# A change to a kernel

A Trainium2 kernel in raw Bass. Each change is traced through the code before it is run; then its result is given, and at the end why.

## The inputs

From the reference program:

~~~python
D_MODEL = 1024
BATCH = 1
SEQ = 256
DEPTH = 2
GRID_W = 64
CTX_LEN = 256
N_EVEN = (DEPTH + 1) // 2
N_ODD = DEPTH // 2
N_MOD = 6
FNET_GROUPS = 4
FNET_GROUP_DIM = 128
FNET_WIDTH = FNET_GROUPS * FNET_GROUP_DIM
NA_HEADS = 8
NA_HEAD_DIM = 64
NA_WIDTH = NA_HEADS * NA_HEAD_DIM
NA_KH_MAX = 8
NA_KW = 16
EVEN_IN_WIDTH = FNET_WIDTH + 3 * NA_WIDTH
EVEN_MIX_WIDTH = FNET_WIDTH + NA_WIDTH
GQA_Q_HEADS = 12
GQA_KV_HEADS = 3
GQA_HEAD_DIM = 64
GQA_Q_WIDTH = GQA_Q_HEADS * GQA_HEAD_DIM
GQA_KV_WIDTH = GQA_KV_HEADS * GQA_HEAD_DIM
Q_BLOCK = 128
ROPE_THETA = 10000.0
S5_GROUPS = 16
S5_GROUP_DIM = 16
S5_WIDTH = S5_GROUPS * S5_GROUP_DIM
S5_STATE = 64
S5_DT_MIN = 0.001
S5_DT_MAX = 0.1
ODD_IN_WIDTH = GQA_Q_WIDTH + 2 * GQA_KV_WIDTH + S5_WIDTH
ODD_MIX_WIDTH = GQA_Q_WIDTH + S5_WIDTH
D_FF_DENSE = 2816
N_EXPERTS = 8
TOP_K = 2
D_FF_EXPERT = 3584
EPS = 1e-6
NEG_INF = -1e30
kernel_name = 'hybrid_fourier_natten_gqa_s5_moe_dit'
~~~

The reference program's inputs, by name, type and shape:

~~~text
x: float32 [1, 256, 1024]
c: float32 [1, 1024]
ctx: float32 [1, 256, 1024]
c_ctx: float32 [1024]
ev_mod_w: float32 [1, 1024, 6144]
ev_mod_b: float32 [1, 6144]
ev_norm_mix: float32 [1, 1024]
ev_norm_ffn: float32 [1, 1024]
ev_w_in: float32 [1, 1024, 2048]
ev_q_gain: float32 [1, 64]
ev_k_gain: float32 [1, 64]
ev_rpb: float32 [1, 8, 15, 31]
ev_w_out: float32 [1, 1024, 1024]
ev_ffn_w1: float32 [1, 1024, 2816]
ev_ffn_w3: float32 [1, 1024, 2816]
ev_ffn_w2: float32 [1, 2816, 1024]
od_mod_w: float32 [1, 1024, 6144]
od_mod_b: float32 [1, 6144]
od_norm_mix: float32 [1, 1024]
od_norm_ffn: float32 [1, 1024]
od_w_in: float32 [1, 1024, 1408]
od_q_gain: float32 [1, 64]
od_k_gain: float32 [1, 64]
od_s5_a_re: float32 [1, 2, 16, 64]
od_s5_a_im: float32 [1, 2, 16, 64]
od_s5_log_step: float32 [1, 2, 16]
od_s5_b_re: float32 [1, 2, 16, 64, 16]
od_s5_b_im: float32 [1, 2, 16, 64, 16]
od_s5_c_re: float32 [1, 2, 16, 16, 64]
od_s5_c_im: float32 [1, 2, 16, 16, 64]
od_s5_d: float32 [1, 256]
od_s5_glu_w: float32 [1, 256, 256]
od_s5_glu_b: float32 [1, 256]
od_w_out: float32 [1, 1024, 1024]
od_router_w: float32 [1, 1024, 8]
od_router_b: float32 [1, 8]
od_exp_w1: float32 [1, 8, 1024, 3584]
od_exp_w3: float32 [1, 8, 1024, 3584]
od_exp_w2: float32 [1, 8, 3584, 1024]
~~~

## The kernel

This version passes the check below. Parts that the changes do not touch are left out, as marked.

~~~python
from contextlib import ExitStack
import numpy as np
import concourse.bass as bass
from concourse import mybir
F32 = mybir.dt.float32
F32R = mybir.dt.float32r
I32 = mybir.dt.int32
ALU = mybir.AluOpType
ACT = mybir.ActivationFunctionType
AX = mybir.AxisListType.X
P = 128
D = 1024
DC = D // P
SEQ = CTX = 256
GRID_W = 64
LAT_TILES, TILES = SEQ // P, (SEQ + CTX) // P
TOK = SEQ + CTX
# ... lines 18 to 30 left out
RING, HALVES, HALF = 3, 6, 2048
FG = [6, 6, 6, 4]
IN_COLS = [(1152, 256), (0, 512), (512, 256), (768, 384)]
UP_SLOTS, DOWN_SLOTS = FC // 2, 2 * len(FG)
# ... lines 35 to 40 left out
S_OUT_E, S_FFN = 28, 30
S_IN_O = S_FFN + UP_SLOTS + DOWN_SLOTS
# ... lines 43 to 49 left out
F_UNITS = 2 * (UP_SLOTS + DOWN_SLOTS)
PASSES = ((0, 0), (0, 1), (1, 0))
RES_FFN = 8 * len(FG)
# ... lines 53 to 96 left out
def build(nc, a, out):
    ctx = ExitStack()
    with ctx:
# ... lines 100 to 103 left out
        bank = [ctx.enter_context(nc.psum_tensor(f"bank{i}", [P, 512], F32)) for i in range(8)]
# ... lines 105 to 112 left out
        X = sb("X", [P, TILES, D])
# ... lines 114 to 119 left out
        with ExitStack() as dense:
# ... lines 121 to 125 left out
            hTr = ffn("hTr", [P, 2, DC, TOK], F32R)
            gTr = ffn("gTr", [P, 2, max(FG), TOK], F32R)
# ... lines 128 to 142 left out
        ss = sb("ss", [P, TILES])
        rstd = sb("rstd", [P, TILES])
# ... lines 145 to 155 left out
        xn = B[:, 0:TILES * D].rearrange("p (t d) -> p t d", t=TILES)
        hn = B[:, 0:4 * TOK * 4].rearrange("p (n t c) -> p n t c", n=4, t=TILES)
# ... lines 158 to 172 left out
        kn = B[:, 1536:3072].rearrange("p (t h b d) -> p t h b d", t=TILES, h=KVH, b=2)
        vn = B[:, 3072:3840].rearrange("p (t c) -> p t c", t=TILES)
        un = B[:, 3840:4864].rearrange("p (t c) -> p t c", t=TILES)
# ... lines 176 to 224 left out
        split_hi, split_lo, unit_done = sem("split_hi"), sem("split_lo"), sem("unit_done")
# ... lines 226 to 244 left out
        ffn_tail = sem("ffn_tail")
        up_silu, g_full, g_hi, g_lo = sem("up_silu"), sem("g_full"), sem("g_hi"), sem("g_lo")
        ht_hi, ht_lo = sem("ht_hi"), sem("ht_lo")
# ... lines 248 to 274 left out
        def part(i, h, n=HALF):
            return (WR if i == 0 else rest)[:, h % HALVES, 0:n]
# ... lines 277 to 282 left out
        for q, ks in enumerate(FG):
            for n in range(sum(FG[:q]) // 2, sum(FG[:q + 1]) // 2):
                F_SLOTS.append(("up", n))
                F_ORDER += [("up", n, m) for m in range(2)]
            for d in range(2):
                F_SLOTS.append(("down", q, d))
                F_ORDER += [("down", q, d, kh) for kh in range(2)]
        def read(i):
# ... lines 291 to 293 left out
            if i < S_FFN:
                return res_psum, 7 + i - S_OUT_E
            if i < S_IN_O:
                return unit_done, 2 * (i - S_FFN + 1)
# ... lines 298 to 300 left out
        IN_JOBS = [(n, t) for n in range(4) for t in range(LAT_TILES if n in (1, 2) else TILES)]
        ATTN_E = 2 * NA_HEADS
        def unit_width(g):
            what = F_ORDER[g]
            return HALF if what[0] == "up" else FG[what[1]] // 2 * 512
# ... lines 306 to 332 left out
        def _(sp):
# ... lines 334 to 339 left out
            for i, (what, n) in enumerate(EARLY):
# ... lines 341 to 343 left out
            for j, what in enumerate(F_SLOTS):
                if what[0] == "up":
                    load(S_FFN + j, a["ffn_up"][what[1]])
                else:
                    load(S_FFN + j, a["ffn_down"][2 * what[1] + what[2]], FG[what[1]] // 2 * 512)
            for n in range(3):
                load(S_IN_O + n, a["od_in"][n], IN_COLS[n][1] * DC // 2)
            sp.wait_ge(unit_done, F_UNITS)
# ... lines 352 to 374 left out
            def expert_half(e, n, u, wait):
                h = (2 * S_MOE + u) % HALVES
                if wait:
                    sp.wait_ge(unit_done, F_UNITS + E_UNITS * n + u - HALVES + 1)
                    sp.sem_inc(halves_reused, 1)
# ... lines 380 to 403 left out
        def _(pe):
# ... lines 405 to 465 left out
            def qk_turn_even():
                for j in range(8):
# ... lines 468 to 472 left out
                    for t in range(TILES):
# ... lines 474 to 497 left out
                        mm.then_inc(four_b, 1)
            def attention(steps, j0):
                n = len(steps)
                for r in range(n + 2):
                    if r < n:
                        q, k, keys = steps[r][0:3]
                        i = 2 * (j0 + r)
                        if i >= 2:
                            pe.wait_ge(exp_done, i - 1)
                        for h in range(2):
                            pe.matmul(bank[(i + h) % 3][:, 0:keys], q[h], k[h], start=True, stop=True).then_inc(scores[h], 1)
                        if steps is EVEN_STEPS:
                            if r == 0:
                                pe.wait_ge(four_o, 8)
                            modulation(LATE + r, (0, 1))
                    if r >= 2:
                        pe_pv(steps[r - 2], j0 + r - 2)
                    if 1 <= r <= n:
                        for h in range(2):
                            i = 2 * (j0 + r - 1) + h
                            pe.wait_ge(prob_ready, i + 1)
                            if i >= 2:
                                pe.wait_ge(pt_ready, i - 1)
                            for c in range(steps[r - 1][2] // P):
                                mm = pe.transpose(bank[3 + i % 2][:, c * P:(c + 1) * P],
                                                  prob[:, i % 3, c * P:(c + 1) * P], ident)
                            mm.then_inc(prob_turned, 1)
                        if steps is EVEN_STEPS:
                            modulation_turn(LATE + r - 1)
                    if steps is ODD_STEPS:
                        s5_step(r)
            def pe_pv(step, k):
                keys, v = step[2:4]
                pe.wait_ge(pt_ready, 2 * k + 2)
                if k >= 1:
                    pe.wait_ge(o_ready, k)
                o = bank[5][:, P * (k % 2):P * (k % 2) + P]
                for c in range(keys // P):
                    for h in range(2):
                        mm = pe.matmul(o[HALVES2[h], :], v[h][c], pT[:, k % 2, h, c * P:(c + 1) * P],
                                       start=(c == 0), stop=(c == keys // P - 1))
                        if c == keys // P - 1:
                            mm.then_inc(o_psum, 1)
            def gate_row(q, x):
                layer, m, streams = GATES[q]
                s, half = divmod(x, 2)
                k = 2 * sum(GATES[i][2] for i in range(q)) + x
                if k >= 1:
                    pe.wait_ge(gate_ready, k)
                else:
                    pe.wait_ge(four_o, 8)
                for j in range(4):
                    c = m + 4 * half + j
                    mm = pe.matmul(bank[7][:, j * P:(j + 1) * P], mod[layer][:, c, s:s + 1].to_broadcast([P, P]), ident,
                                   start=True, stop=True)
                mm.then_inc(gate_psum, 1)
            def w_out(slot0, tiles, oTv, r0, gate):
                for b in range(2 * tiles):
                    t, half = divmod(b, 2)
                    if t == 0:
                        wait_slot(pe, slot0 + half)
                    w = slot(slot0 + half).rearrange("p (k n) -> p k n", k=DC)
                    if slot0 == S_OUT_E and b == 3:
                        pe.wait_ge(mod_ready, 1)
                    if b >= 4:
                        pe.wait_ge(res_gated, r0 + b - 3)
                    for c in range(DC):
                        mm = pe.matmul(bank[3 + b % 4][:, :], oTv[:, c, t * P:(t + 1) * P],
                                       w[:, c, :], start=(c == 0), stop=(c == DC - 1))
                    mm.then_inc(res_psum, 1)
                    if b < tiles:
                        gate_row(gate, b)
            def dense_swiglu(r0):
                for u, what in enumerate(F_ORDER):
                    pe.wait_ge(split_lo, u + 1)
                    if what[0] == "up":
                        n, m = what[1:]
                        w = [part(i, 2 * S_FFN + u).rearrange("p (k n) -> p k n", k=DC) for i in range(2)]
                        if n:
                            pe.wait_ge(up_silu if m == 0 else g_full, 2 * n)
# ... lines 578 to 587 stand in the diff
                                                   stop=(c == DC - 1 and x == 2))
                    else:
                        q, d, kh = what[1:]
                        k0, ks = sum(FG[:q]), FG[q] // 2
                        w = [part(i, 2 * S_FFN + u, ks * 512).rearrange("p (k n) -> p k n", k=ks) for i in range(2)]
                        if kh == 0:
                            if d == 0 and q:
                                pe.wait_ge(res_gated, r0 + 8 * q - 4)
                            if d == 0 and q == 0:
# ... lines 597 to 612 stand in the diff
                            for t in range(TILES):
                                for x, (i, j) in enumerate(PASSES):
                                    mm = pe.matmul(bank[t + (4 if d == 0 else 0)][:, :],
                                                   gTr[:, i, c, t * P:(t + 1) * P], w[j][:, k, :],
                                                   start=(c == 0 and x == 0), stop=(c == FG[q] - 1 and x == 2))
                    mm.then_inc(unit_done, 1)
                    if u < 4:
                        gate_row(1, u)
            pe.wait_ge(cond_ready, 1)
            pe.wait_ge(cst_landed, 16)
            for s in range(4):
                modulation(s, (0, 1))
                if s:
                    modulation_turn(s - 1)
            modulation_turn(3)
            norm_turn(0)
            w_in_even()
            qk_turn_even()
            fourier()
            pe.wait_ge(qk_act, 4)
            pe.wait_ge(qk_dve, 4)
            attention(EVEN_STEPS, 0)
            pe.wait_ge(o_ready, len(EVEN_STEPS))
            pe.wait_ge(four_o, 8)
# ... lines 637 to 642 stand in the diff
                    if t == 0:
                        wait_slot(pe, S_IN_O + n)
                    if i >= 4:
                        pe.wait_ge(*((in_copied, i + 5) if i < 8 else (in_normed, i + 1)))
                    w_ = IN_COLS[n][1]
                    h = 2 * ((S_IN_O + n) % RING)
                    w = ring[:, h:h + 2, 0:DC // 2 * w_].rearrange("p h (k n) -> p h k n", n=w_)
                    for c in range(DC):
                        mm = pe.matmul(bank[4 + i % 4][:, 0:w_], hT[:, c, t * P:(t + 1) * P], w[:, c // 4, c % 4, :],
                                       start=(c == 0), stop=(c == DC - 1))
                    mm.then_inc(in_psum, 1)
            def turn_odd():
                for jj in range(6):
                    j = 8 + jj
                    if jj == 0:
                        pe.wait_ge(head_ready, 12)
                    if jj == 3:
                        pe.wait_ge(head_ready, 16)
                    pe.wait_ge(qk_act if j % 2 == 0 else qk_dve, j // 2)
                    for t in range(4):
                        o = bank[j % 2][:, t * P:(t + 1) * P]
                        if jj < 3:
                            mm = pe.transpose(o, qn[:, t % 2, (2 * jj + t // 2) * P:(2 * jj + t // 2 + 1) * P], ident)
                        else:
                            mm = pe.transpose(o, kn[:, t, jj - 3, :, :].rearrange("p b d -> p (b d)"), ident)
                    mm.then_inc(qk_turned, 1)
            def s5_tables():
                pe.wait_ge(wet_landed, 16)
                for k in range(8):
                    if k == 2:
                        pe.wait_ge(in_normed, 16)
                    if k >= 3:
                        pe.wait_ge(we_dve if k % 2 else we_act, (k - 3) // 2 + 1)
                    for x in range(4):
                        mm = pe.transpose(bank[2 + k % 3][:, x * P:(x + 1) * P], w_et(2 * k + x // 2, x % 2), ident)
                    mm.then_inc(we_turned, 1)
                for g in range(S5_GROUPS):
                    if g % 8 == 0:
                        pe.wait_ge(u_act if g == 0 else u_dve, 1)
                    mm = pe.transpose(bank[6 + g // 8][:, 64 * (g % 8):64 * (g % 8) + 64], U2[:, g, :], ident[0:64, 0:64])
                    if g % 8 == 7:
                        mm.then_inc(u_turned, 1)
                pe.wait_ge(pad_ready, 1)
                pe.wait_ge(wo_landed, 16)
                for j in range(PAIRS):
                    o = bank[5][32 * (j % 4):32 * (j % 4) + 32, 240 * (j // 4):240 * (j // 4) + 240]
                    f, r = j, PAIRS + j
                    every = slice(0, P)
                    pe.matmul(o[:, 0:128], pad[:, 0, r, :], w_o(r, 0, 1, every), start=True, stop=False)
                    pe.matmul(o[:, 0:128], pad[:, 1, r, :], w_o(r, 1, 1, every), start=False, stop=False)
                    pe.matmul(o[:, 112:128], pad[:, 0, f, :], w_o(f, 0, 0, every)[:, 0:16], start=False, stop=False)
                    pe.matmul(o[:, 128:240], pad[:, 0, f, :], w_o(f, 0, 0, every)[:, 16:128], start=False, stop=False)
                    mm = pe.matmul(o[:, 112:240], pad[:, 1, f, :], w_o(f, 1, 0, every), start=False, stop=True)
                mm.then_inc(lag_psum, 1)
            def s5_local(d, js):
                if js[0] == 0:
                    if d == 0:
                        pe.wait_ge(we_act, 4)
                        pe.wait_ge(we_dve, 4)
                        pe.wait_ge(ut_act, 2)
                        pe.wait_ge(ut_dve, 2)
                    else:
                        pe.wait_ge(s5_e_used, 1)
                for j in js:
                    for i in range(2):
                        for c in range(2):
                            mm = pe.matmul(bank[6 + c][64 * i:64 * i + 64, 64 * j:64 * j + 64],
                                           W_E[:, PAIRS * d + j, c, 64 * i:64 * i + 64], UT[d][:, 2 * j + i, :],
                                           start=True, stop=True)
                if js[-1] == PAIRS - 1:
                    mm.then_inc(s5_e, 1)
            def s5_out(q):
                if q == 0:
                    pe.wait_ge(t_landed, 16 * CHUNK)
                    pe.wait_ge(s5_prev, 2)
                half = slice(64 * (q % 2), 64 * (q % 2) + 64)
                for x in range(5):
                    for j in range(4):
                        g = 4 * j + q
                        o = bank[6 + q % 2][32 * j:32 * j + 32, 128 * (q // 2):128 * (q // 2) + 128]
# ... lines 723 to 781 left out
            for o, parts in ((0, [(tri, 0)]), (8, [(one, 0), (tri, 1)]), (16, [(one, 0), (one, 1)])):
                for k, (m, t) in enumerate(parts):
# ... lines 784 to 802 left out
            def expert(e, rnd):
                n = e + NE * rnd
                g = F_UNITS + E_UNITS * n
                pe.wait_ge(xe_lo, n + 1 + rnd)
                for u in range(E_UNITS):
                    pe.wait_ge(split_lo, g + u + 1)
                    w = [part(i, 2 * S_MOE + u) for i in range(2)]
                    if u < 2 * W13_SLOTS:
                        m, kh = divmod(u, 2)
                        if kh == 0:
                            pe.wait_ge(e_gated, W13_SLOTS * n + m + 1)
                        for k in range(4):
                            for x, (i, j) in enumerate(PASSES):
                                mm = pe.matmul(bank[m % 2][:, :], xer[:, i, 4 * kh + k, :],
                                               w[j][:, 512 * k:512 * k + 512],
                                               start=(kh == 0 and k == 0 and x == 0),
                                               stop=(kh == 1 and k == 3 and x == 2))
                        mm.then_inc(unit_done, 1)
                        if kh == 1 and m >= 1:
                            turn_hidden(n, m - 1)
                    else:
                        v = u - 2 * W13_SLOTS
                        pe.wait_ge(heT_lo, 2 + W13_SLOTS * n + v + 1)
                        for k in range(2):
                            c = 2 * v + k
                            for h in range(2):
                                for x, (i, j) in enumerate(PASSES):
# ... lines 830 to 832 left out
                        mm.then_inc(unit_done, 1)
# ... lines 834 to 882 left out
        def _(act):
# ... lines 884 to 899 left out
            def squares(q):
# ... lines 901 to 903 left out
                for t in range(tiles):
                    if q:
                        act.wait_ge(res_done, before - (tiles - 1 - t if q == 2 else 2 * (tiles - 1 - t)))
                    if q == 1 and t == TILES - 1:
# ... lines 908 to 914 left out
            def modulate(q):
                layer, sh, sc = NORMS[q][0:3]
                act.wait_ge(coef_ready, q + 1)
                for c in range(0, DC, 2):
                    act.wait_ge(xn_turned, DC * q + c + 1)
                    if q == 1 and c >= 4:
                        act.wait_ge(ht_lo, c - 3)
# ... lines 922 to 927 left out
                    for cc in (c, c + 1) if q == 1 else ():
                        act.wait_ge(ht_act if cc == c else ht_dve, (DC + cc) // 2 + 1)
                        act.activation(hTr[:, 0, cc, :], hf[:, cc % 4, :], ACT.Copy).then_inc(ht_hi, 1)
# ... lines 931 to 1006 left out
            def split(g, h):
                act.wait_ge(half_landed[h % HALVES], 16 * (h // HALVES + 1))
                if g >= HALVES:
                    act.wait_ge(unit_done, g - HALVES + 1)
                n = unit_width(g)
                act.activation(part(0, h, n), ring[:, h % HALVES, 0:n], ACT.Copy).then_inc(split_hi, 1)
            act.wait_ge(mod_turned, 24)
            for g in range(2):
                split(g, 2 * S_FFN + g)
            squares(1)
            modulate(1)
            for g in range(2, AHEAD):
                split(g, 2 * S_FFN + g)
            for u, what in enumerate(F_ORDER):
                if u + AHEAD < F_UNITS:
                    split(u + AHEAD, 2 * S_FFN + u + AHEAD)
                if what[0] == "down":
                    continue
                n, m = what[1:]
                if m == 0:
                    act.wait_ge(unit_done, u + 1)
# ... lines 1028 to 1031 left out
                else:
                    for f in range(2):
                        act.wait_ge(g_full, 2 * n + f + 1)
                        act.activation(gTr[:, 0, (2 * n + f) % max(FG), :], gf[:, f, :], ACT.Copy).then_inc(g_hi, 1)
# ... lines 1036 to 1040 left out
            for i, (n, t) in enumerate(IN_JOBS):
                act.wait_ge(in_psum, 16 + i + 1)
                ps = bank[4 + i % 4]
                if n == 0:
                    act.activation(un[:, t, :], ps[:, 0:256], ACT.Copy).then_inc(in_copied, 1)
                    continue
# ... lines 1047 to 1071 left out
            def split_unit(n, u):
                h = 2 * S_MOE + u
                act.wait_ge(half_landed[h % HALVES], 16 * (h // HALVES + 1) + n * (16 * E_UNITS // HALVES))
                act.wait_ge(unit_done, F_UNITS + E_UNITS * n + u - HALVES + 1)
                act.activation(part(0, h), ring[:, h % HALVES, :], ACT.Copy).then_inc(split_hi, 1)
# ... lines 1077 to 1090 left out
            def tasks(n, u, rnd):
                g = F_UNITS + E_UNITS * n
                if u < 2 * W13_SLOTS and u % 2 == 1:
                    m = u // 2
                    act.wait_ge(unit_done, g + u + 1)
# ... lines 1096 to 1102 left out
                if u == E_UNITS - 1:
                    act.wait_ge(unit_done, g + E_UNITS)
# ... lines 1105 to 1150 left out
        def _(dve):
# ... lines 1152 to 1170 left out
            def modulated(layer, lo, hi, norms):
# ... lines 1172 to 1187 left out
                if layer:
                    dve.sem_inc(mod_ready, 1)
# ... lines 1190 to 1196 left out
            def normed_tile(q, t):
                dve.wait_ge(square_sum, sum(NORMS[i][3] for i in range(q)) + t + 1)
                rsqrt_mean(rstd[:, t:t + 1], ss[:, t:t + 1], D)
                dve.tensor_scalar(XN(q, t), X[:, t, :], rstd[:, t:t + 1], None, ALU.mult).then_inc(xn_ready, 1)
            def modulate(q):
                layer, sh = NORMS[q][0:2]
                for c in range(1, DC, 2):
                    dve.wait_ge(xn_turned, DC * q + c + 1)
                    if q == 1 and c >= 4:
                        dve.wait_ge(ht_lo, c - 3)
# ... lines 1207 to 1212 left out
                    for cc in (c - 1, c) if q == 1 else ():
                        dve.wait_ge(ht_hi, cc + 1)
                        dve.tensor_tensor(hTr[:, 1, cc, :], hf[:, cc % 4, :], hTr[:, 0, cc, :].bitcast(F32),
                                          ALU.subtract).then_inc(ht_lo, 1)
            def gated_sum(half_tiles, r0, banks, buf, gate, wait):
                for k, (half, t) in enumerate(half_tiles):
# ... lines 1219 to 1262 left out
                dve.wait_ge(four_b, u + 1)
                if u == 0:
                    dve.wait_ge(qk_turned, 8)
                dve.tensor_copy(oT[:, g, s * SEQ:(s + 1) * SEQ], bank[6 + u % 2][:, 0:SEQ]).then_inc(four_o, 1)
            def attention(steps, j0, oTv, c0):
                n = len(steps)
                for r in range(n + 2):
                    if r < n:
                        keys, _, p, s, t = steps[r][2:7]
                        for h in range(2):
                            i = 2 * (j0 + r) + h
                            sc = bank[i % 3]
                            dve.wait_ge(scores[h], j0 + r + 1)
                            if steps is EVEN_STEPS and s == 0:
                                dve.wait_ge(bias_ready, 2 * p + h + 1)
                                dve.tensor_tensor(sc[:, 0:SEQ], sc[:, 0:SEQ], bias[(2 * p + h) % 4][:, t * SEQ:(t + 1) * SEQ],
                                                  ALU.add).then_inc(bias_used, 1)
                                dve.wait_ge(bias_used, i + 1)
                            if i >= 4:
                                dve.wait_ge(exp_done, i - 3)
                            dve.tensor_reduce(nmax[:, i % 4:i % 4 + 1], sc[:, 0:keys], AX, ALU.max,
                                              negate=True).then_inc(row_max, 1)
                        for h in range(2):
                            i = 2 * (j0 + r) + h
                            dve.wait_ge(exp_done, i + 1)
                            step(dve.reciprocal(rinv[:, i % 4:i % 4 + 1], rsum[:, i % 4:i % 4 + 1]))
                            dve.tensor_scalar(prob[:, i % 3, 0:keys], prob[:, i % 3, 0:keys], rinv[:, i % 4:i % 4 + 1],
                                              None, ALU.mult).then_inc(prob_ready, 1)
                        if steps is EVEN_STEPS:
                            modulation_row(LATE + r)
                    if r >= 2:
                        k = j0 + r - 2
                        p, s, t = steps[r - 2][4:7]
                        dve.wait_ge(o_psum, 2 * k + 2)
                        dve.tensor_copy(oTv[:, c0 + p, s * SEQ + t * P:s * SEQ + (t + 1) * P],
                                        bank[5][:, P * (k % 2):P * (k % 2) + P]).then_inc(o_ready, 1)
                    if steps is ODD_STEPS:
                        for x in (2 * r, 2 * r + 1):
                            s5_step(x)
            attention(EVEN_STEPS, 0, oT, 4)
            halves4 = [(half, t) for t in range(4) for half in range(2)]
            modulated(0, 32, 48, (1,))
            modulated(1, 0, 48, (2, 3))
            def split(g):
                h, n = 2 * S_FFN + g, unit_width(g)
                dve.wait_ge(split_hi, g + 1)
                dve.tensor_tensor(part(1, h, n), ring[:, h % HALVES, 0:n], part(0, h, n).bitcast(F32),
                                  ALU.subtract).then_inc(split_lo, 1)
            gated_sum(halves4[:2], 0, [3, 4], tmp, G, 0)
            split(0)
            gated_sum(halves4[2:4], 2, [5, 6], tmp, G, 0)
            normed_tile(1, 0)
            split(1)
            gated_sum(halves4[4:6], 4, [3, 4], tmp, G, 0)
            normed_tile(1, 1)
            gated_sum(halves4[6:], 6, [5, 6], tmp, G, 0)
            normed_tile(1, 2)
            normed_tile(1, 3)
            modulate(1)
            for g in range(2, AHEAD):
                split(g)
            for u, what in enumerate(F_ORDER):
                if u + AHEAD < F_UNITS:
                    split(u + AHEAD)
                if what[0] == "up" and what[2] == 1:
                    n = what[1]
                    dve.wait_ge(unit_done, u + 1)
                    dve.wait_ge(up_silu, 2 * n + 2)
                    if n:
                        dve.wait_ge(g_lo, 2 * n)
                    for f in range(2):
                        dve.tensor_tensor(gf[:, f, :], sil[:, f, :], bank[2 + f][:, :], ALU.mult).then_inc(g_full, 1)
                    for f in range(2):
                        c = (2 * n + f) % max(FG)
                        dve.wait_ge(g_hi, 2 * n + f + 1)
                        dve.tensor_tensor(gTr[:, 1, c, :], gf[:, f, :], gTr[:, 0, c, :].bitcast(F32),
                                          ALU.subtract).then_inc(g_lo, 1)
                if what[0] == "down" and what[3] == 1 and u < F_UNITS - 1:
                    q, d = what[1:3]
                    dve.wait_ge(unit_done, u + 1)
# ... lines 1343 to 1352 stand in the diff
                heads = (0, 8, 4, 3)[n]
                w_ = heads * HD
                dve.wait_ge(in_squared, 8 + i + 1)
                dve.tensor_reduce(hss[:, 0:heads], sqo[:, i % 2, 0:w_].rearrange("p (h d) -> p h d", d=HD), AX,
                                  ALU.add).then_inc(in_summed, 1)
                dve.wait_ge(in_summed, 8 + i + 1)
                rsqrt_mean(hss[:, 0:heads], hss[:, 0:heads], HD)
                dst = (kn[:, t, :, 0, :] if n == 3 else
                       qn[:, t, 512 * (n - 1):512 * (n - 1) + w_].rearrange("p (h d) -> p h d", d=HD))
                dve.tensor_tensor(dst, bank[4 + i % 4][:, 0:w_].rearrange("p (h d) -> p h d", d=HD),
                                  hss[:, 0:heads].unsqueeze(2).to_broadcast([P, heads, HD]),
                                  ALU.mult).then_inc(in_normed, 1)
                dve.wait_ge(in_normed, 8 + i + 1)
            for k in range(0, 8, 2):
                dve.wait_ge(we_turned, k + 1)
                dve.tensor_copy(W_E[:, 2 * k:2 * k + 2, :, :].rearrange("p u c s -> p (u c s)"),
                                bank[2 + k % 3][:, :]).then_inc(we_dve, 1)
            dve.wait_ge(u_landed, 16)
            dve.tensor_copy(U2[:, 8:16, :].rearrange("p g (b n) -> p b g n", b=CHUNK),
                            U[:, :, 128:256].rearrange("p b (g n) -> p b g n", g=8)).then_inc(u_dve, 1)
            dve.wait_ge(pad_ready, 1)
            for h in range(2):
                dve.wait_ge(ut_act, h + 1)
                dve.tensor_copy(UT[1][:, 8 * h:8 * h + 8, :].rearrange("p g (s a) -> p (g s) a", s=2)[:, :, ::-1],
                                UT[0][:, 8 * h:8 * h + 8, :].rearrange("p g (s a) -> p (g s) a", s=2)).then_inc(ut_dve, 1)
            dve.wait_ge(lag_psum, 1)
            step(dve.tensor_copy(lag.rearrange("p h m -> p (h m)"), bank[5][:, 0:480]))
            for h in range(2):
                zero_lag = lag[:, h, 112:128]
                ins = dve.scalar_tensor_tensor(out=zero_lag, in0=cst[:, C_E16:C_E16 + 16],
                                               scalar=vec[:, V_D + h:V_D + h + 1], in1=zero_lag,
                                               op0=ALU.mult, op1=ALU.add)
            step(ins)
            dve.sem_inc(lag_ready, 1)
            for j in range(9, 14, 2):
                dve.wait_ge(qk_turned, j + 1)
                jj = j - 8
                dve.tensor_copy(HT[:, 512 * jj:512 * jj + 512], bank[1][:, :]).then_inc(qk_dve, 1)
            def s5_step(r):
                d, x = divmod(r, 6)
                if d < 2:
                    of = slice(PAIRS * d, PAIRS * d + PAIRS)
                    er, ei = [bank[6 + c][:, :].rearrange("p (u a) -> p u a", u=PAIRS) for c in range(2)]
                    co, si = rot[0][:, of, :], rot[1][:, of, :]
                    t0, t1 = [v.rearrange("p (u a) -> p u a", u=PAIRS) for v in vt]
                    back = slice(31, 63)
                    b = [v.rearrange("p (u a) -> p u a", u=PAIRS) for v in bt]
                    if x == 0:
                        if d == 0:
                            dve.wait_ge(rot_landed, 16)
                        dve.wait_ge(s5_e, d + 1)
                        dve.tensor_tensor(zz[0][:, of, :], er, co, ALU.mult)
                        dve.tensor_tensor(t0, ei, si, ALU.mult)
                        dve.tensor_tensor(zz[1][:, of, :], ei, co, ALU.mult)
                        step(dve.tensor_tensor(t1, er, si, ALU.mult))
                        dve.sem_inc(s5_e_used, 1)
                    if x == 1:
                        dve.tensor_tensor(zz[0][:, of, :], zz[0][:, of, :], t0, ALU.add)
                        step(dve.tensor_tensor(zz[1][:, of, :], zz[1][:, of, :], t1, ALU.subtract))
                    if 1 <= x < 4:
                        for y in ((0, 1, 2), (3, 4, 5), (6, 7))[x - 1]:
                            u = PAIRS * d + y
                            r8 = s5v[:, S_R, u:u + 1].to_broadcast([P, 64])
                            for c in range(2):
                                ins = dve.tensor_tensor_scan(zz[c][:, u, :], r8, zz[c][:, u, :], 0.0, ALU.mult, ALU.add)
                        step(ins)
                    if x == 4:
                        zr, zi, co, si = (v[:, :, back] for v in (zz[0][:, of, :], zz[1][:, of, :], co, si))
                        dve.tensor_tensor(b[0], zr, co, ALU.mult)
                        dve.tensor_tensor(b[1], zi, si, ALU.mult)
                        dve.tensor_tensor(b[2], zr, si, ALU.mult)
                        step(dve.tensor_tensor(b[3], zi, co, ALU.mult))
                    if x == 5:
                        o = [Sp[:, c, of, :] if d == 0 else Sp[:, c, of, ::-1] for c in range(2)]
                        dve.tensor_tensor(o[0], b[0], b[1], ALU.subtract)
                        step(dve.tensor_tensor(o[1], b[2], b[3], ALU.add))
                        dve.sem_inc(s5_prev, 1)
                if r == 22:
                    dve.wait_ge(glu_sig, 1)
                    dve.tensor_tensor(oTo[:, 6:8, :], y5s[:, :, :], y5[:, :, :], ALU.mult).then_inc(ssm_ready, 1)
            attention(ODD_STEPS, ATTN_E, oTo, 0)
            def split_unit(n, u):
                h = 2 * S_MOE + u
                dve.wait_ge(split_hi, F_UNITS + E_UNITS * n + u + 1)
                dve.tensor_tensor(part(1, h), ring[:, h % HALVES, :], part(0, h).bitcast(F32),
                                  ALU.subtract).then_inc(split_lo, 1)
# ... lines 1439 to 1444 left out
            normed_tile(3, 0)
            gated_sum(halves2[3:], 11 + RES_FFN, [6], tmp, G, 8)
            normed_tile(3, 1)
# ... lines 1448 to 1458 left out
            for k, (src, hot) in enumerate(((R_L, R_O1), (R_L2, R_O2))):
# ... lines 1460 to 1469 left out
            dve.sem_inc(sel_ready, 1)
# ... lines 1471 to 1483 left out
            def tasks(n, u, rnd):
                g = F_UNITS + E_UNITS * n
# ... lines 1486 to 1534 left out
            def experts(rnd):
                iota, rank = cst[:, C_IOTA:C_IOTA + P], (R_POS, R_POS2)[rnd]
                if rnd:
                    dve.sem_inc(y_lo, 2)
# ... lines 1539 to 1563 left out
            dve.sem_inc(e_gated, 2)
            dve.sem_inc(heT_lo, 2)
            dve.sem_inc(e_added, 1)
# ... lines 1567 to 1577 left out
        def _(pool):
# ... lines 1579 to 1583 left out
            def residual(half_tiles, r0, buf):
                for k, (half, t) in enumerate(half_tiles):
# ... lines 1586 to 1603 left out
            for part in LN2_PARTS:
                step(pool.tensor_scalar(V(5), V(4), -part, None, ALU.mult))
# ... lines 1606 to 1621 left out
            for part in TURN_PARTS:
                step(pool.tensor_scalar(V(20), K_, -part, None, ALU.mult))
# ... lines 1624 to 1666 left out
            def gains(n):
                for t in range(TILES):
# ... lines 1669 to 1731 left out
            for q in range(len(FG)):
# ... lines 1733 to 1743 left out
            pool.sem_inc(pad_ready, 1)
            for i, (n, t) in enumerate(IN_JOBS[4:]):
# ... lines 1746 to 1787 left out
def host_layout(inp):
# ... lines 1789 to 1794 left out
    for q, n in enumerate(("ev_norm_mix", "ev_norm_ffn", "od_norm_mix", "od_norm_ffn")):
        v[:, V_NORM + 8 * q:V_NORM + 8 * q + 8] = cols(f[n][0])
    for q, n in enumerate(("ev_mod_b", "od_mod_b")):
# ... lines 1798 to 1805 left out
    for q, n in enumerate(("ev_q_gain", "ev_k_gain", "od_q_gain", "od_k_gain")):
# ... lines 1807 to 1817 left out
    def slots(w, cols):
        x = np.zeros((len(cols), 2, P, HALF), np.float32)
        for i, (at, n) in enumerate(cols):
# ... lines 1821 to 1825 left out
    arrays.update(ev_mod=strips(f["ev_mod_w"][0]), ev_in=strips(f["ev_w_in"][0]), od_mod=strips(f["od_mod_w"][0]),
                  ev_out=strips(f["ev_w_out"][0]), od_out=strips(f["od_w_out"][0]),
                  od_in=slots(f["od_w_in"][0], IN_COLS))
# ... lines 1829 to 1831 left out
    for q, ks in enumerate(FG):
        part = f["ev_ffn_w2"][0][P * sum(FG[:q]):P * sum(FG[:q + 1])].reshape(2, ks // 2, P, 2, 512)
        down[2 * q:2 * q + 2, :, :, :ks // 2 * 512] = part.transpose(3, 0, 2, 1, 4).reshape(2, 2, P, ks // 2 * 512)
# ... lines 1835 to 1853 left out
~~~

## The check

Each version is built for the chip and then run in the instruction-level simulator with its race detector on. The run must end, and the outputs must be finite and agree with the reference within bounds. A version can fail by a data race, a semaphore race, a deadlock, NaN or inf, wrong values, a read of memory that it has not written, or a refusal by the build. The simulator fills memory that was never written with NaN and refuses most reads of bytes that still belong to an earlier tile.

## Change 1, to the kernel above

~~~diff
--- before.py
+++ after.py
@@ -578,10 +578,16 @@
                         if u and F_ORDER[u - 1][0] == "down":
                             q = F_ORDER[u - 1][1]
                             pe.wait_ge(res_gated, r0 + 8 * (q + 1))
-                        for f in range(2):
+                        if u == 0:
                             for c in range(DC):
-                                if u == 0 and f == 0:
-                                    pe.wait_ge(ht_lo, c + 1)
+                                pe.wait_ge(ht_lo, c + 1)
+                                for f in range(2):
+                                    for x, (i, j) in enumerate(PASSES):
+                                        mm = pe.matmul(bank[f][:, :], w[i][:, c, f * P:(f + 1) * P],
+                                                       hTr[:, j, c, :], start=(c == 0 and x == 0),
+                                                       stop=(c == DC - 1 and x == 2))
+                        for f in range(2) if u else ():
+                            for c in range(DC):
                                 for x, (i, j) in enumerate(PASSES):
                                     mm = pe.matmul(bank[2 * m + f][:, :], w[i][:, c, f * P:(f + 1) * P],
                                                    hTr[:, j, c, :], start=(c == 0 and x == 0),
@@ -597,16 +603,21 @@
                                 pe.wait_ge(gate_ready, 8)
                             if d == 1:
                                 pe.wait_ge(g_full, k0 + FG[q])
+                        if u == F_UNITS - 2:
+                            pe.wait_ge(split_lo, F_UNITS)
+                            both = [[part(i, 2 * S_FFN + u + x, ks * 512).rearrange("p (k n) -> p k n", k=ks)
+                                     for x in range(2)] for i in range(2)]
+                            for t in range(TILES):
+                                for c in range(FG[q]):
+                                    for x, (i, j) in enumerate(PASSES):
+                                        mm = pe.matmul(bank[t][:, :], gTr[:, i, c, t * P:(t + 1) * P],
+                                                       both[j][c // ks][:, c % ks, :],
+                                                       start=(c == 0 and x == 0), stop=(c == FG[q] - 1 and x == 2))
+                                mm.then_inc(ffn_tail, 1)
+                            continue
                         if u == F_UNITS - 1:
-                            for t in range(TILES):
-                                for k in range(ks):
-                                    c = ks * kh + k
-                                    for x, (i, j) in enumerate(PASSES):
-                                        mm = pe.matmul(bank[t][:, :], gTr[:, i, c, t * P:(t + 1) * P], w[j][:, k, :],
-                                                       start=False, stop=(c == FG[q] - 1 and x == 2))
-                                if t < TILES - 1:
-                                    mm.then_inc(ffn_tail, 1)
-                        for k in range(ks) if u < F_UNITS - 1 else ():
+                            continue
+                        for k in range(ks):
                             c = ks * kh + k
                             if d == 0:
                                 pe.wait_ge(g_lo, k0 + c + 1)
@@ -637,6 +648,7 @@
             w_out(S_OUT_E, 4, oT, 0, 0)
             norm_turn(1)
             dense_swiglu(8)
+            pe.sem_inc(unit_done, 2)
             def w_in_odd():
                 wait_ht(2)
                 for i, (n, t) in enumerate(IN_JOBS):
@@ -1343,10 +1355,11 @@
                     gated_sum([(d, t) for t in range(4)], 8 + 8 * q + 4 * d, [4, 5, 6, 7] if d == 0 else [0, 1, 2, 3],
                               tmpf, GF, 8)
             for t in range(TILES):
-                dve.wait_ge(*((ffn_tail, t + 1) if t < TILES - 1 else (unit_done, F_UNITS)))
+                dve.wait_ge(ffn_tail, t + 1)
                 gated_sum([(1, t)], 4 + RES_FFN + t, [t], tmpf, GF, 8)
-                if t:
-                    normed_tile(2, t - 1)
+                if t >= 2:
+                    normed_tile(2, t - 2)
+            normed_tile(2, TILES - 2)
             normed_tile(2, TILES - 1)
             modulate(2)
             for i, (n, t) in enumerate(IN_JOBS[4:]):
~~~

### Trace

1. The hunks, in order:
   - Hunk 1, unit `u == 0`: the loops over `c` and `f` swap. Each chunk of `hTr` now feeds banks 0 and 1 in turn, after `ht_lo >= c + 1`. Later units keep the old order.
   - Hunk 2, the tail: units `F_UNITS - 2` and `F_UNITS - 1` fuse into one nest, tile by tile, into banks 0 to 3, with a wait for `split_lo >= F_UNITS`. `ffn_tail` gets four increments. Both units `continue` past `mm.then_inc(unit_done, 1)`.
   - Hunk 3: `pe.sem_inc(unit_done, 2)` follows `dense_swiglu(8)`.
   - Hunk 4, DVE: tile `t` waits for `ffn_tail >= t + 1`, and `normed_tile(2, ...)` runs two tiles late.

2. Constants. `FG = [6, 6, 6, 4]` sums to 22, so there are 11 up slots and 8 down slots, and `F_UNITS = 38`. For q=3, `k0 = 18` and `ks = 2`. Its up units are 30 to 33, its down units 34 and 35 (d=0) and 36 and 37 (d=1). The fused unit is u=36.

3. Hunk 1 arithmetic. At u=0, n=0 and m=0, so the old `bank[2 * m + f]` is the new `bank[f]`. Each bank takes 8 x 3 matmuls. `start` is true only at c=0, x=0, and `stop` only at c=7, x=2. The two open groups are in different banks. The Trainium skill's PSUM page gives the zero region as one 2 KiB bank, so neither start clears the other's bits. The last `mm` is bank 1's final matmul, and `unit_done` still covers both banks because matmuls complete in program order.

4. Does bank 1 still hold something unread when its first write moves forward? Formerly the f=0 pass had waited up to `ht_lo >= 8` before bank 1 was touched. Now only `ht_lo >= 1` precedes it. The preceding PE work is `norm_turn(1)`, whose transposes ACT and DVE read in `modulate(1)`. Its banks are in left-out lines. If one of them were bank 1, the readers of later chunks would be unordered with this write. Bank 0 was already written after `ht_lo >= 1`, which says nothing of bank 1. This stays an open risk that the printed lines cannot settle.

5. Fused weights. `both[i][x]` is `part(i, 60 + 36 + x, 1024)`, that is halves 96 % 6 = 0 and 97 % 6 = 1, viewed as k=2, n=512. For c = 0..3, `c // ks` is 0,0,1,1 and `c % ks` is 0,1,0,1. The `x` of the comprehension is local to it. The operand pair is `gTr[i]` with `both[j]`, matching the old `w[j]`. All shapes are in bounds.

6. Is the second half split in time? `pe.wait_ge(split_lo, F_UNITS)` stands before the nest. ACT's `split(37, ...)` needs `unit_done >= 37 - 6 + 1 = 32`, which units 0 to 31 deliver. DVE's matching split needs `split_hi >= 38`. Neither needs unit 36, so there is no cycle.

7. Banks 0 to 3 before the tail. At q=3 the up units first waited for `res_gated >= 8 + 24 = 32`, so q=2's sums had been read. Units 30 to 33 then reused the banks. At u=36 `pe.wait_ge(g_full, k0 + FG[q])` is 22, and each `g_full` product follows `dve.wait_ge(up_silu, 2 * n + 2)`, so the reads by ACT and DVE are over. The d=0 units had waited for `g_lo` up to 22, which covers `gTr`. Each tile starts its own bank afresh with c=0, x=0. These accesses are closed.

8. Hunk 4. The fused loop increments `ffn_tail` at t=0,1,2,3, and DVE waits for 1,2,3,4. Each increment is attached to the tile's last matmul, so the bank is finished. `normed_tile` runs for tile 0 at t=2, tile 1 at t=3, then tiles 2 and 3: all four, in order. `square_sum` and `res_done` keep their counts, and delaying the normalization removes none of their producers. This is sound.

9. Total of `unit_done`. Units 0 to 35 add 36 at matmul completion, and the new line adds 2, giving 38. MoE waits such as `F_UNITS + E_UNITS * n + u - HALVES + 1` keep their base. The total is right; when each value arrives is another matter.

10. When does `pe.sem_inc(unit_done, 2)` fire? It is a semaphore operation on the PE sequencer with no wait in front of it that depends on unit 35's completion or on the tail's. The Trainium skill's PSUM page says that sequencer instructions wait only for earlier instructions to be dispatched, and that such an increment is no completion signal. The tail has 4 x 4 x 3 = 48 matmuls and the TensorE queue is 64 deep, so the line can run with the whole tail, and some of unit 35 before it, still in flight. Elsewhere the printed code often puts `step(...)` before a `sem_inc`, as with `lag_ready` and `s5_e_used`. Here nothing like it stands.

11. Which waits can be met by the wrong increment? At u=35 DVE executes `dve.wait_ge(unit_done, 36)` before reading banks 4 to 7. The intended 36th increment is unit 35's last matmul. With 34 or 35 increments landed, the sequencer's +2 gives 36 or 37 and meets the wait. Does a PE wait between unit 35 and the line forbid this? The waits there are `split_lo >= 37`, `g_full >= 22` and `split_lo >= 38`. None depends on unit 35's completion or on DVE's wait for 36. The suspicion holds: two unordered kinds of increment can satisfy the same wait.

12. Other waiters. `read(i)` gives `unit_done, 2 * (i - S_FFN + 1)` for the ring loads, so slots near the end wait for 36 and 38. `sp.wait_ge(unit_done, F_UNITS)` can pass once unit 35 has finished, while tail matmuls still read `gTr` and the split weights. What SP then loads is left out. If it overlaps the dense area, a data race follows too. The later MoE `split_unit` waits of 37 and 38 lose their completion meaning as well, though later dependencies delay them.

13. Weighing. The fused arithmetic, the `ffn_tail` chain and the normalization order hold. The main fault is the bare sequencer increment on `unit_done`, which mixes with completion increments at DVE's wait for 36 and lets the wait for 38 pass early. A detector that follows this ordering should report a semaphore race. A data race from the early bank 1 write or from SP's loads comes second, because its deciding lines are left out. The remaining chance of a pass rests on the simulator retiring this increment behind the matmuls. The forecast is a semaphore race.

Verdict before the run: it fails with a semaphore race (chance of passing: 36 in 100).

### Result

The version failed with a semaphore race.

~~~text
SemaphoreRace: PE (I-4136) increments semaphore 108:unit_done from 36 to 38 and is not ordered after SP (I-200)'s wait for it >= 36, which can be met by PE (I-4056) (incremented it to 35), PE (I-4083) (incremented it to 36) and also by this update: on hardware the wait may pass after either.
~~~

## Trying a fix

Steps 10 to 12 found it. PE (I-4136) is hunk 3's `pe.sem_inc(unit_done, 2)`, 36 to 38; SP (I-200)'s wait for 36 is likely the ring-load wait of step 12. Both counts must ride on tail matmuls, after the last reads of units 36 and 37.

~~~diff
--- before.py
+++ after.py
@@ -614,5 +614,8 @@
                                                        both[j][c // ks][:, c % ks, :],
                                                        start=(c == 0 and x == 0), stop=(c == FG[q] - 1 and x == 2))
-                                mm.then_inc(ffn_tail, 1)
+                                    if t == TILES - 1 and c % ks == ks - 1:
+                                        mm.then_inc(unit_done, 1)
+                                if t < TILES - 1:
+                                    mm.then_inc(ffn_tail, 1)
                             continue
                         if u == F_UNITS - 1:
@@ -649,5 +652,4 @@
             norm_turn(1)
             dense_swiglu(8)
-            pe.sem_inc(unit_done, 2)
             def w_in_odd():
                 wait_ht(2)
@@ -1356,5 +1358,5 @@
                               tmpf, GF, 8)
             for t in range(TILES):
-                dve.wait_ge(ffn_tail, t + 1)
+                dve.wait_ge(*((ffn_tail, t + 1) if t < TILES - 1 else (unit_done, F_UNITS)))
                 gated_sum([(1, t)], 4 + RES_FFN + t, [t], tmpf, GF, 8)
                 if t >= 2:
~~~

In the last tile, c=1 ends the reads of unit 36's weights and c=3 those of unit 37's. Their matmuls raise `unit_done` to 37 and 38, in program order after unit 35's 36, so the total stays 38. No matmul carries two increments: `ffn_tail` ends at 3, and DVE takes the last tile from `unit_done`. The early write of bank 1 remains a risk, since the banks of `norm_turn` are not printed. Chance of passing: 82 in 100.

The patched version passed the check.

The run confirms that two matmul-attached increments end the race and that the total of 38 still lets every waiter finish; the patched version was not run on a chip. The patch cures the fault. The try's "must" is too strict: a PE wait for `ffn_tail >= 4` before the `sem_inc`, with the fourth `ffn_tail` increment kept, would also order the two counts after unit 35's increment (not run). The patch gives up one part of hunk 4: DVE takes the last tile from `unit_done >= F_UNITS` again, not from a fourth `ffn_tail`. The fused nest, hunk 1 and the later `normed_tile` calls stay, though no run tested them alone.

## Why change 1 failed

The deciding rule comes from the simulator's ordering of semaphores: an increment that a wait did not count is safe when it is ordered after the wait, or after the increments that the wait counted. Before the change, units 36 and 37 raised `unit_done` from their last matmuls, and matmuls complete in program order, so the second condition held. The bare `sem_inc` is ordered after neither: no wait on the PE queue places it behind SP's wait or behind unit 35's completion.

A chip could be harmed (not run). SP's wait in the message, taken as the ring load of step 12 because the body of `load` is left out, guards ring halves. DVE's `dve.wait_ge(unit_done, u + 1)` at u = 35 guards banks 4 to 7 and could pass with unit 35 in flight. `sp.wait_ge(unit_done, F_UNITS)` could pass during the tail.

The trace in hindsight. The forecast was right. Step 10 decided it, with step 11's arithmetic of 34 or 35 plus 2. The trace worked the case at DVE's wait for 36, while the message names SP's, which is likely the one that step 12 derived from `read(i)`. Step 4 rested on the left-out banks of `norm_turn(1)`. The patched version keeps that loop order, so the doubt about bank 1 is closed as far as the simulator checks it. The early passing of SP's wait for 38 in step 12 is removed by the repair; what SP loads there is left out.

To carry over. When fused work drops completion increments, check whether each replacement increment is attached to the last matmul that its waiters need, or is ordered by a wait or an explicit drain after that matmul and also after the earlier waits or after the increments that they count; a bare `sem_inc` on the PE queue with no such order can meet waits meant for matmuls still in flight.
